# A change to a kernel

A Trainium2 kernel in raw Bass for eight cores. Each change is traced through the code before it is run; then its result is given, and at the end why.

## The inputs

From the reference program:

~~~python
D_MODEL = 1024
BATCH = 8
SEQ = 4096
DEPTH = 1
GRID_W = 64
EPS = 1e-6
ATTN_HEADS = 8
ATTN_KV_HEADS = 2
ATTN_HEAD_DIM = 64
ATTN_WIDTH = ATTN_HEADS * ATTN_HEAD_DIM
KV_WIDTH = ATTN_KV_HEADS * ATTN_HEAD_DIM
Q_BLOCK = 128
ROPE_THETA = 10000.0
MLSTM_HEADS = 4
MLSTM_HEAD_DIM = 128
MLSTM_WIDTH = MLSTM_HEADS * MLSTM_HEAD_DIM
MLSTM_CHUNK = 64
CONV_WIDTH = 5
N_GATES = 4 * MLSTM_HEADS
FORGET_BIAS_LO = 3.0
FORGET_BIAS_HI = 6.0
MIX_WIDTH = ATTN_WIDTH + MLSTM_WIDTH
IN_PROJ_WIDTH = ATTN_WIDTH + 2 * KV_WIDTH + 4 * MLSTM_WIDTH + N_GATES
FFN_HIDDEN = 256 * ((8 * D_MODEL + 3 * 256 - 1) // (3 * 256))
def setup_inputs(seed: int = 0) -> dict:
    key = jax.random.key(seed)
    ks = jax.random.split(key, 18)
    nrm = lambda k, shape, s: jax.random.normal(k, shape, jnp.float32) * s
    gain = lambda k, shape: 1.0 + nrm(k, shape, 0.02)
    f_bias = jnp.linspace(FORGET_BIAS_LO, FORGET_BIAS_HI, MLSTM_HEADS, dtype=jnp.float32)
    gate_offset = jnp.zeros((4, MLSTM_HEADS), jnp.float32).at[1].set(f_bias).at[3].set(f_bias)
    gate_b = (nrm(ks[10], (DEPTH, 4, MLSTM_HEADS), 0.1) + gate_offset).reshape(DEPTH, N_GATES)
    return {
        'x': nrm(ks[0], (BATCH, SEQ, D_MODEL), 1.0),
        'c': nrm(ks[1], (BATCH, D_MODEL), 1.0),
        'w_ada': nrm(ks[2], (DEPTH, D_MODEL, 6 * D_MODEL), D_MODEL ** -0.5),
        'b_ada': nrm(ks[3], (DEPTH, 6 * D_MODEL), 0.02),
        'norm_mix_g': gain(ks[4], (DEPTH, D_MODEL)),
        'w_in': nrm(ks[5], (DEPTH, D_MODEL, IN_PROJ_WIDTH), D_MODEL ** -0.5),
        'q_norm_g': gain(ks[6], (DEPTH, ATTN_HEAD_DIM)),
        'k_norm_g': gain(ks[7], (DEPTH, ATTN_HEAD_DIM)),
        'conv_w': nrm(ks[8], (DEPTH, CONV_WIDTH, 2 * MLSTM_WIDTH), CONV_WIDTH ** -0.5),
        'conv_b': nrm(ks[9], (DEPTH, 2 * MLSTM_WIDTH), 0.02),
        'gate_b': gate_b,
        'mlstm_norm_g': gain(ks[11], (DEPTH, MLSTM_WIDTH)),
        'w_out': nrm(ks[12], (DEPTH, MIX_WIDTH, D_MODEL), MIX_WIDTH ** -0.5),
        'norm_ffn_g': gain(ks[13], (DEPTH, D_MODEL)),
        'w_gate': nrm(ks[14], (DEPTH, D_MODEL, FFN_HIDDEN), D_MODEL ** -0.5),
        'w_up': nrm(ks[15], (DEPTH, D_MODEL, FFN_HIDDEN), D_MODEL ** -0.5),
        'w_down': nrm(ks[16], (DEPTH, FFN_HIDDEN, D_MODEL), FFN_HIDDEN ** -0.5),
        'final_norm_g': gain(ks[17], (D_MODEL,)),
    }
~~~

## The kernel

This version passes the check below. Parts that the changes do not touch are left out, as marked.

~~~python
import math
from contextlib import ExitStack
import numpy as np
import concourse.bass as bass
import concourse.mybir as mybir
from concourse.bass_utils import run_bass_kernel_spmd
F32 = mybir.dt.float32
BF16 = mybir.dt.bfloat16
AF = mybir.ActivationFunctionType
ALU = mybir.AluOpType
AX = mybir.AxisListType
S = 4096
D = 1024
NT = 32
NB = 8
NJ = 22
EPS = 1e-6
def build():
    nc = bass.Bass("TRN2", target_bir_lowering=False)
    pe, act, dve, pool, sp = nc.tensor, nc.scalar, nc.vector, nc.gpsimd, nc.sync
    def din(name, shape, dt=F32):
        return nc.dram_tensor(name, list(shape), dt, kind="ExternalInput").ap()
    x_d = din("x", [S, D])
    cT_d = din("cT", [128, 8])
    wada_d = din("w_ada", [12, 128, 8, 512])
# ... lines 26 to 28 left out
    win_d = din("w_in", [128, 8, 2832])
# ... lines 30 to 39 left out
    wd_d = din("w_down", [128, NJ, 1024])
    fng_d = din("fngb", [128, 1024])
    ident_d = din("ident", [128, 128])
    triu_d = din("triu", [128, 128])
    tril_d = din("tril", [128, 128])
# ... lines 45 to 53 left out
    wg_s = nc.dram_tensor("wg_s", [NJ * 128, 1024], BF16).ap()
    wu_s = nc.dram_tensor("wu_s", [NJ * 128, 1024], BF16).ap()
    with ExitStack() as es:
        def sb(stack, name, shape, dt):
            return stack.enter_context(nc.sbuf_tensor("s_" + name, list(shape), dt))
        def sem(name):
            return es.enter_context(nc.semaphore(name))
        def sems(name, n):
            return [sem("%s%d" % (name, i)) for i in range(n)]
        psall = es.enter_context(nc.psum_tensor("psall", [128, 4096], F32))
        psall_b = psall.bitcast(BF16)
        ps = [psall[:, i * 512:(i + 1) * 512] for i in range(8)]
# ... lines 66 to 71 left out
        masku = sb(es, "masku", [128, 128], BF16)
        maskl = sb(es, "maskl", [128, 128], BF16)
# ... lines 74 to 90 left out
        mrow = sb(es, "mrow", [1, 512], F32)
        wo = sb(es, "wo", [128, 8, 1024], BF16)
# ... lines 93 to 98 stand in the diff
        ada_row, ada_mrow, ada_col, ada_mod = (sem(n) for n in ("ada_row", "ada_mrow", "ada_col", "ada_mod"))
        mk_s = sem("mk_s")
        def pe_ada_row(n, wbuf, bank):
            for k in range(8):
                mm = pe.matmul(bank[0:1, :], cond[:, k:k + 1], wbuf[:, k, :], start=(k == 0), stop=(k == 7))
            mm.then_inc(ada_row, 1)
        def pe_ada_col(n, bank):
            pe.wait_ge(ada_mrow, n + 1)
            for q in range(4):
                mm = pe.matmul(bank[:, q:q + 1], mrow[0:1, q * 128:(q + 1) * 128], ones_f[0:1, 0:1], start=True, stop=True)
# ... lines 109 to 120 left out
        with ExitStack() as pm:
            KT = sb(pm, "KT", [128, S], BF16)
            Vaug = sb(pm, "Vaug", [128, NT, 2, 64], BF16)
# ... lines 124 to 132 left out
            with ExitStack() as p1:
                win = sb(p1, "win", [128, 8, 2832], BF16)
# ... lines 135 to 155 left out
                qk_st = [sb(p1, "qk_st%d" % i, [128, 512], BF16) for i in range(4)]
# ... lines 157 to 164 stand in the diff
                pe_q, pe_kv, act_qk, pool_kv, pool_t, pool_rs = (sem(n) for n in ("pe_q", "pe_kv", "act_qk", "pool_kv", "pool_t", "pool_rs"))
                dve_r, dve_qn, pe_qkT, act_T = (sem(n) for n in ("dve_r", "dve_qn", "pe_qkT", "act_T"))
                pe_fm, act_fm, pe_v, dve_v, pe_conv, act_conv = (sem(n) for n in ("pe_fm", "act_fm", "pe_v", "dve_v", "pe_conv", "act_conv"))
                pool_edge, dve_dg, dve_ones = sem("pool_edge"), sem("dve_dg"), sem("dve_ones")
# ... lines 169 to 186 left out
                def sp_stage1():
# ... lines 188 to 200 left out
                    def load_trig(b):
                        if b >= 2:
                            sp.wait_ge(dve_r, 36 * (b - 1))
                        sp.dma_start(out=cos_t[b % 2][:], in_=cos_d[:, 4 * b:4 * b + 4, :]).then_inc(trig_in[b % 2], 16)
                        sp.dma_start(out=sin_t[b % 2][:], in_=sin_d[:, 4 * b:4 * b + 4, :]).then_inc(trig_in[b % 2], 16)
# ... lines 206 to 209 left out
                    def store_conv(n):
# ... lines 211 to 223 stand in the diff
                        if tb == NB:
# ... lines 225 to 230 left out
                        if tb < NB:
                            sp.wait_ge(dve_v, 4 * tb + 4)
                            if tb + 2 < NB:
                                load_trig(tb + 2)
                            for h in range(4):
                                sp.dma_start(out=vm_s[h][:, 4 * tb:4 * tb + 4, :], in_=v_st[tb % 2][:, h]).then_inc(v_out[tb % 2], 16)
                            for o in range(4):
                                sp.wait_ge(act_fm, 12 * tb + 9 + o)
# ... lines 239 to 247 stand in the diff
                        pool.wait_ge(act_sq, 4 * b + 4)
                        pool.tensor_scalar(rstd[:, sl], ssp[:, sl], 1.0 / D, EPS, op0=ALU.mult, op1=ALU.add).then_inc(pool_xs, 1)
# ... lines 250 to 263 stand in the diff
                    for p in range(NT):
                        i, tb, ti = p % 3, p // 4, p % 4
                        pool.wait_ge(act_qk, 2 * p + 2)
                        pool.tensor_copy(Vaug[:, p], qkf[i][:, 640:768].rearrange("p (g d) -> p g d", g=2)).then_inc(pool_kv, 1)
                        pool.tensor_tensor(out=GT[:, p, :], in0=qkf[i][:, 768:784], in1=gateb[:], op=ALU.add).then_inc(pool_kv, 1)
                        pool.wait_ge(dve_r, 9 * p + 3)
                        pool.tensor_scalar(ss10[i][:], ss10[i][:], 1.0 / 64, EPS, op0=ALU.mult, op1=ALU.add).then_inc(pool_t, 1)
                        pool.wait_ge(pool_t, p + 1)
                        pool.tensor_tensor(out=ss10[i][:], in0=ss10[i][:], in1=nhalf[:, 0:10], op=ALU.pow).then_inc(pool_rs, 1)
                        if ti == 1 and tb:
# ... lines 274 to 277 left out
                                pool.wait_ge(pe_conv, 8 * (tb - 1))
# ... lines 279 to 284 stand in the diff
                    pe.wait_ge(const_pool, 16)
                    pe.wait_ge(dve_const, 4)
                    pe.wait_ge(cond_done, 1)
                    def turn_x(b, u):
                        bank = psb[u] if b == 0 else psb[0]
                        pe.wait_ge(dve_xn, 4 * b + 4)
                        if b:
                            pe.wait_ge(dve_hT, 2 * (4 * b + u))
                        for kk in range(2):
                            k = 2 * u + kk
                            for i in range(4):
# ... lines 296 to 309 stand in the diff
                        if p:
# ... lines 311 to 314 left out
                    def feature(tb, f):
# ... lines 316 to 318 left out
                        for k in range(8):
                            mm = pe.matmul(ps[4 + n % 2][:, :], win[:, k, FMC + f * 128:FMC + (f + 1) * 128], hT[tb % 2][:, k, :], start=(k == 0), stop=(k == 7))
# ... lines 321 to 337 left out
                    for tb in range(NB):
                        pe.wait_ge(dve_hT, 8 * (tb + 1))
                        for ti in range(4):
# ... lines 341 to 346 left out
                            for k in range(8):
                                mm = pe.matmul(ps[2][:, :], hT[tb % 2][:, k, tsl], win[:, k, 0:512], start=(k == 0), stop=(k == 7))
# ... lines 349 to 351 left out
                            for k in range(8):
                                mm = pe.matmul(ps[3][:, 0:272], hT[tb % 2][:, k, tsl], win[:, k, 512:784], start=(k == 0), stop=(k == 7))
                            mm.then_inc(pe_kv, 1)
# ... lines 355 to 360 stand in the diff
                                pe.wait_ge(win_in[2], 16)
# ... lines 362 to 369 stand in the diff
                                for f in ((), (0, 1), (2, 3, 4, 5, 6), (7,))[ti]:
# ... lines 371 to 379 stand in the diff
                    for f in range(4, 8):
                        conv(8 * (NB - 1) + f)
                    turn_qk(NT - 1)
                def act_stage1():
                    act.wait_ge(c_in, 16)
                    act.activation(out=cond[:], in_=cTt[:], func=AF.Silu).then_inc(cond_done, 1)
                    def square(tt):
                        act.wait_ge(x_in[tt % 4], 16 * (tt // 4 + 1))
                        if tt:
                            act.wait_ge(act_sq, tt)
                        act.activation(out=junkp[:], in_=xp[tt % 4][:], func=AF.Square, accum_out=ssp[:, tt:tt + 1]).then_inc(act_sq, 1)
                    def turned(p):
# ... lines 392 to 396 left out
                        act.copy(out=KT[:, p * 128:(p + 1) * 128], in_=psb[1][:, 512:640]).then_inc(act_T, 1)
                    def conv(n):
# ... lines 399 to 401 left out
                            act.wait_ge(v_out[0], 64 * (NB // 2))
# ... lines 403 to 409 stand in the diff
                        for ti in range(4):
# ... lines 411 to 416 left out
                            act.copy(out=qkf[i][:, 0:512], in_=ps[2][:, :]).then_inc(act_qk, 1)
                            act.wait_ge(pe_kv, p + 1)
                            act.copy(out=qkf[i][:, 512:784], in_=ps[3][:, 0:272]).then_inc(act_qk, 1)
                            if ti < 2:
                                for f in range(4 * ti, 4 * ti + 4):
# ... lines 422 to 427 left out
                                    act.copy(out=raw[tb % 2][:, f, 2:514], in_=ps[4 + n % 2][:, :]).then_inc(act_fm, 1)
                            if p >= 2:
                                turned(p - 2)
# ... lines 431 to 438 stand in the diff
                            act.wait_ge(pe_fm, n + 1)
                            if tb:
                                act.wait_ge(so_out[o], 16 * tb)
                            act.activation(out=so_st[o][:], in_=ps[4 + n % 2][:, :], func=AF.Sigmoid).then_inc(act_fm, 1)
# ... lines 443 to 448 left out
                def dve_stage1():
# ... lines 450 to 464 left out
                    def turned_x(b, u):
                        bank = psb[u] if b == 0 else psb[0]
                        dve.wait_ge(pe_xT, 4 * b + u + 1)
                        for kk in range(2):
                            k = 2 * u + kk
                            dve.tensor_scalar(hT[b % 2][:, k, :], bank[:, kk * 512:(kk + 1) * 512], scale1[:, k:k + 1], sh1[:, k:k + 1],
                                              op0=ALU.mult, op1=ALU.add).then_inc(dve_hT, 1)
# ... lines 472 to 487 left out
                    dve_ada_col(0, ps[5])
                    norm_x(0)
                    for n in range(1, 4):
                        dve_ada_row(n, ps[4])
                        dve_ada_col(n, ps[5])
                    dve_mk_scale(scale1, 8, gmixT, 0)
                    dve.wait_ge(mk_s, 2)
                    for u in range(4):
                        turned_x(0, u)
                    dve.wait_ge(rope_in, 80)
# ... lines 498 to 504 stand in the diff
                            for f in range(8):
                                for k5 in range(5):
                                    dve.tensor_scalar(Dg[:, f, k5, :], ident[:], convw[:, f, k5:k5 + 1], None, op0=ALU.mult).then_inc(dve_dg, 1)
# ... lines 508 to 511 left out
                        dve.tensor_tensor(out=sqb[:], in0=qk, in1=qk, op=ALU.mult).then_inc(dve_r, 1)
                        dve.tensor_tensor(out=qg[:], in0=qk, in1=g10[:], op=ALU.mult).then_inc(dve_r, 1)
# ... lines 514 to 520 left out
                        for a in range(2):
                            cosa = cos_t[tb % 2][:, ti, a * 16:(a + 1) * 16].unsqueeze(1).unsqueeze(1).broadcast_to([128, 10, 2, 16])
                            sina = sin_t[tb % 2][:, ti, a * 16:(a + 1) * 16].unsqueeze(1).unsqueeze(1).broadcast_to([128, 10, 2, 16])
                            dve.tensor_tensor(out=v5(tcs[:])[:, :, a], in0=v5(qg[:])[:, :, a], in1=cosa, op=ALU.mult).then_inc(dve_r, 1)
                            dve.tensor_tensor(out=v5(tsn[:])[:, :, a], in0=v5(qg[:])[:, :, a], in1=sina, op=ALU.mult).then_inc(dve_r, 1)
                        dve.wait_ge(dve_r, r0 + 7)
                        dve.tensor_tensor(out=v5(qk)[:, :, :, 0, :], in0=v5(tcs[:])[:, :, :, 0, :], in1=v5(tsn[:])[:, :, :, 1, :], op=ALU.subtract).then_inc(dve_r, 1)
                        dve.tensor_tensor(out=v5(qk)[:, :, :, 1, :], in0=v5(tcs[:])[:, :, :, 1, :], in1=v5(tsn[:])[:, :, :, 0, :], op=ALU.add).then_inc(dve_r, 1)
                        if p:
# ... lines 530 to 537 stand in the diff
                g2b = sb(p2, "g2b", [128, 1024], F32)
                fngb = sb(p2, "fngb", [128, 1024], F32)
                mb = sb(p2, "mb", [128, 8, 512], BF16)
                xt5 = sb(p2, "xt5", [128, 2048], F32)
# ... lines 542 to 546 left out
                wa2 = xt5.bitcast(BF16)[:, :].rearrange("p (k n) -> p k n", k=8)
# ... lines 548 to 572 left out
                wa2_in, out_in, bw_in, sig_in = sem("wa2_in"), sems("out_in", 3), sems("bw_in", 3), sems("sig_in", 2)
                den_w, den_r, rec_w, rec_r = (sem(n) for n in ("den_w", "den_r", "rec_w", "rec_r"))
                yst_out, y4_out, wcast = sems("yst_out", 2), sems("y4_out", 2), sem("wcast")
                dve_dsb, dve_dsum = sem("dve_dsb"), sem("dve_dsum")
                pe_S, act_exp, pe_PV, dve_osb, dve_rec, pool_yst = (sem(n) for n in ("pe_S", "act_exp", "pe_PV", "dve_osb", "dve_rec", "pool_yst"))
# ... lines 578 to 584 stand in the diff
                NS, T0, NI = 512, 4, 160
                third = {-1: ("kt_b", 0)}
# ... lines 587 to 647 left out
                def sp_stage2():
# ... lines 649 to 692 left out
                    for T in range(NS):
# ... lines 694 to 705 left out
                        if T == 330:
                            sp.wait_ge(gv_out, 32)
                            sp.dma_start(out=g1b[:], in_=gv_s[0:1, :].broadcast_to([128, 1024])).then_inc(g1_in, 16)
                            sp.dma_start(out=g2b[:], in_=gv_s[1:2, :].broadcast_to([128, 1024])).then_inc(fng_in, 16)
                            sp.dma_start(out=fngb[:], in_=fng_d).then_inc(fng_in, 16)
                        if T == 350:
                            sp.wait_ge(ada_row, 12)
                            for i in range(2):
                                sp.dma_start(out=xt5[:, i * 1024:(i + 1) * 1024], in_=x_d[i * 128:(i + 1) * 128, :]).then_inc(x5_in[i], 16)
                        if T == 462:
                            for i in range(2):
# ... lines 717 to 722 stand in the diff
                        if kind == "first" and I % 8 == 4:
# ... lines 724 to 738 left out
                def pool_stage2():
# ... lines 740 to 749 left out
                    def states(I):
                        w, i, out, fw, bw = of_item(I)
                        if fw:
# ... lines 753 to 756 left out
                            pool.tensor_scalar(Cf[:, (i + 1) % 4, :], Pf[i % 2][:], EG[:, 0, i, j:j + 1], 0.0, op0=ALU.mult, op1=ALU.add).then_inc(pool_cf, 1)
                        if bw:
# ... lines 759 to 762 left out
                            pool.tensor_scalar(Cb[w % 2][:, c - 1, :], Pb[i % 2][:], EG[:, 1, c, w:w + 1], 0.0, op0=ALU.mult, op1=ALU.add).then_inc(pool_cb, 1)
                    pool.wait_ge(pe_fm, 12 * NB)
                    for part in range(4):
                        load_wa(4, part)
# ... lines 767 to 772 stand in the diff
                            load_wo(T // 8 - 48)
# ... lines 774 to 776 left out
                        if kind == "third" and 1 <= I % 8 <= 4 and third.get(I // 8 * 8, ("", 0))[0] == "ada_row" and I // 8 + 2 < 12:
# ... lines 778 to 790 left out
                def pe_stage2():
# ... lines 792 to 898 left out
                    def first_proj(m):
                        hf_, k = m // 8, m % 8
                        if m == 0:
                            pe.wait_ge(wo_in, 64)
                            pe.wait_ge(mb_in, 16)
                            pe.wait_ge(dve_y4, 16)
                        if m == 8:
                            pe.wait_ge(dve_osb, 31)
# ... lines 907 to 913 stand in the diff
                    scores(1)
                    pe.wait_ge(act_conv, 8 * NB)
                    pe.wait_ge(act_gate, 3)
                    for d, tri in ((0, triu), (1, tril)):
                        pe.matmul(ps[7 - d][:, 0:128], tri[:], LP[:, d].rearrange("p c h -> p (c h)"), start=True, stop=True).then_inc(pe_gate, 1)
                    pe.wait_ge(act_fm, 12 * NB)
                    pe.matmul(ps[5][:, 0:256], ones_f[:], LP[:].rearrange("p d c h -> p (d c h)"), start=True, stop=True).then_inc(pe_gate, 1)
                    scores(2)
                    for T in range(NS):
# ... lines 923 to 964 left out
                def dve_stage2():
# ... lines 966 to 1013 left out
                    def third_step(I):
# ... lines 1015 to 1017 left out
                        if kind == "kt_b":
                            j, c0 = n // 4, 8 * (3 - n % 4)
# ... lines 1020 to 1024 left out
                        elif kind == "kt_f":
                            og = n - 4
                            j, c0 = og // 4, 8 * (og % 4)
# ... lines 1028 to 1043 left out
                    def finish(I):
# ... lines 1045 to 1062 left out
                        elif part == 1:
                            dve.tensor_tensor(out=hb[:], in0=H[:, :, 1, 0:128], in1=rr[:, :, 1:2].broadcast_to([128, 8, 128]), op=ALU.mult).then_inc(dve_fin, 1)
                        elif part == 2:
                            dve.wait_ge(dve_fin, f0 + 7)
                            dve.tensor_tensor(out=hf[:], in0=hf[:], in1=hb[:], op=ALU.add).then_inc(dve_fin, 1)
                        elif part == 4:
                            dve.wait_ge(pool_hq, 3 * og + 1)
                            dve.tensor_reduce(out=ssh[:], in_=hb[:], axis=AX.X, op=ALU.add).then_inc(dve_fin, 1)
                        elif part == 5:
                            dve.wait_ge(pool_hq, 3 * og + 3)
                            if og:
# ... lines 1074 to 1079 stand in the diff
                            dve_mk_scale(scale2, 32, gffnT, 1)
                        if T >= 16 and T % 16 == 7:
                            reciprocals(T // 16 - 1)
                        if T >= T0 - 1:
# ... lines 1084 to 1089 left out
                                third_step(I)
                            if fin_item(T) is not None:
# ... lines 1092 to 1107 stand in the diff
                xn = [Vflat[:, i * 1024:(i + 1) * 1024] for i in range(4)]
                wd_in = sem("wd_in")
                wg_in, wu_in, ot_out = sems("wg_in", 4), sems("wu_in", 4), sems("ot_out", 2)
# ... lines 1111 to 1118 stand in the diff
                        eng.wait_ge(y4_out[i], 16 * 8)
                sq_order = [(5, t) for t in range(4)]
                for tb in range(NB):
# ... lines 1122 to 1127 left out
                            sq_order.append((6, 4 * tb + ti))
# ... lines 1129 to 1159 stand in the diff
                        for n in range(max(4, NJ * tb), NJ * (tb + 1)):
                            load_w(n)
                        if tb + 1 < NB:
                            load_mix(tb + 1)
                            for ti in range(4):
                                load_x5(4 * tb + 4 + ti)
                def pool_stage5():
                    def rstd5(tt):
                        pool.wait_ge(act_sq5, sq_place[(5, tt)] + 1)
                        pool.tensor_scalar(ss[:, tt:tt + 1], ss[:, tt:tt + 1], 1.0 / D, EPS, op0=ALU.mult, op1=ALU.add).then_inc(pool_n5, 1)
                        pool.wait_ge(pool_n5, 2 * tt + 1)
                        pool.tensor_tensor(out=ss[:, tt:tt + 1], in0=ss[:, tt:tt + 1], in1=nhalf[:, 0:1], op=ALU.pow).then_inc(pool_n5, 1)
                    def rstd6(tt):
                        pool.wait_ge(act_sq5, sq_place[(6, tt)] + 1)
                        pool.tensor_scalar(ss3[:, tt:tt + 1], ss3[:, tt:tt + 1], 1.0 / D, EPS, op0=ALU.mult, op1=ALU.add).then_inc(pool_n6, 1)
                        pool.wait_ge(pool_n6, 2 * tt + 1)
                        pool.tensor_tensor(out=ss3[:, tt:tt + 1], in0=ss3[:, tt:tt + 1], in1=nhalf[:, 0:1], op=ALU.pow).then_inc(pool_n6, 1)
# ... lines 1177 to 1187 stand in the diff
                        if kind == 5:
                            rstd5(tt)
# ... lines 1190 to 1197 left out
                def pe_stage5():
                    def out_proj(tt):
# ... lines 1200 to 1202 left out
                        for hf_ in range(2):
                            if tt >= 4:
                                bank = 7 - hf_
                                pe.wait_ge(dve_r1, 3 * (tt - 1) + hf_ + 1)
                            else:
                                bank = (7, 4)[hf_] if tt == 2 else (6, 5)[hf_]
# ... lines 1209 to 1277 left out
                def act_stage5():
                    def square(kind, tt):
                        src = x1[:, (tt // 4) % 2, tt % 4, :] if kind == 5 else x2t[tt % 2][:]
                        m = sq_place[(kind, tt)]
                        if kind == 5:
                            act.wait_ge(dve_r1, 3 * tt + 3)
                        else:
                            act.wait_ge(dve_x2, 3 * tt + 3)
                        if m:
                            act.wait_ge(act_sq5, m)
                        act.activation(out=junk[:], in_=src, func=AF.Square, accum_out=(ss if kind == 5 else ss3)[:, tt:tt + 1]).then_inc(act_sq5, 1)
# ... lines 1289 to 1299 left out
                    for tb in range(NB):
                        for j in range(NJ):
                            n = NJ * tb + j
                            act.wait_ge(pe_g, n + 1)
                            if n >= 2:
                                act.wait_ge(dve_hid, n - 1)
                            act.activation(out=sg[n % 2][:], in_=ps[2 * (j % 2)][:, :], func=AF.Silu).then_inc(act_sg, 1)
                        for kind, tt in sq_order[4:]:
                            if (kind == 5 and tt // 4 == tb + 1) or (kind == 6 and tt // 4 == tb):
# ... lines 1309 to 1327 stand in the diff
                            dve.wait_ge(pe_xT5, tt // 4 * 4)
                        dve.tensor_scalar(xn[tt % 4][:], x1[:, (tt // 4) % 2, tt % 4, :], ss[:, tt:tt + 1], None, op0=ALU.mult).then_inc(dve_xn5, 1)
                    def turned(b):
                        for u in (1, 3):
                            dve.wait_ge(pe_xT5, 4 * b + u + 1)
                            for kk in range(2):
                                k = 2 * u + kk
                                dve.tensor_scalar(h2T[:, k, :], psb[u][:, kk * 512:(kk + 1) * 512], scale2[:, k:k + 1], sh2[:, k:k + 1],
                                                  op0=ALU.mult, op1=ALU.add).then_inc(ev5_dve, 1)
                    def gated(tt, hf_):
                        hs = slice(hf_ * 512, (hf_ + 1) * 512)
                        dve.wait_ge(pe_d, 2 * tt + hf_ + 1)
                        if tt < 2 and hf_ == 0:
                            dve.wait_ge(pool_yst, 32)
                            dve.wait_ge(den_w, 64 * 32)
                        elif hf_ == 0:
                            dve.wait_ge(ot_out[tt % 2], 16 * (tt // 2))
                        dve.tensor_tensor(out=x2t[tt % 2][:, hs], in0=ps[4 + hf_][:, :], in1=g2b[:, hs], op=ALU.mult).then_inc(dve_x2, 1)
                    def residual2(tt):
                        dve.wait_ge(dve_x2, 3 * tt + 2)
                        dve.tensor_tensor(out=x2t[tt % 2][:], in0=x2t[tt % 2][:], in1=x1[:, (tt // 4) % 2, tt % 4, :], op=ALU.add).then_inc(dve_x2, 1)
                    def final(tt):
# ... lines 1350 to 1357 stand in the diff
                        norm1(tt)
# ... lines 1359 to 1361 left out
                    dve.wait_ge(fng_in, 32)
                    for tb in range(NB):
                        for j in range(NJ):
                            n = NJ * tb + j
                            dve.wait_ge(act_sg, n + 1)
                            dve.wait_ge(pe_u, n + 1)
# ... lines 1368 to 1467 left out
~~~

## The check

Each version is built for the chip and then run in the instruction-level simulator with its race detector on. The run must end, and the outputs must be finite and agree with the reference within bounds. A version can fail by a data race, a semaphore race, a deadlock, NaN or inf, wrong values, a read of memory that it has not written, or a refusal by the build. The simulator fills memory that was never written with NaN and refuses most reads of bytes that still belong to an earlier tile. The race detector takes semaphore waits and drains, with what follows from them, as order. Queue order serves between TensorE's matmuls and transposes, except in the row-tile case below; on another engine it does not order a compute instruction's write after an earlier compute instruction's read, whatever the distance. It also counts as data races, when nothing orders them, two engines on one PSUM bank and 32-partition quadrant, reads included; two matmuls from different row tiles of one tiling mode into one bank and quadrant; and two Pool instructions in which different Q7 cores both read or both write the same 16 partitions, the cores being counted from each operand's start partition. A wait on an engine's compute instruction covers its earlier compute instructions. Most reads of SBUF or PSUM bytes last written under another tensor's name are refused, padding included.

## Change 1, to the kernel above

~~~diff
--- before.py
+++ after.py
@@ -93,6 +93,7 @@
         wo_in, gv_out = sem("wo_in"), sem("gv_out")
         sh1, sh2 = modT[:, 0:8], modT[:, 24:32]
         const_pool = sem("const_pool")
+        mask_in = sem("mask_in")
         const_sp = sem("const_sp")
         dve_const = sem("dve_const")
         cond_done = sem("cond_done")
@@ -157,8 +158,9 @@
                 so_st = [sb(p1, "so_st%d" % i, [128, 512], BF16) for i in range(4)]
                 v_st = [sb(p1, "v_st%d" % i, [128, 4, 4, 129], BF16) for i in range(2)]
                 wa = [raw[i][:].rearrange("p a b -> p (a b)")[:, 0:4096].rearrange("p (k n) -> p k n", k=8) for i in range(2)]
+                wa += [KT[:].rearrange("p (k n) -> p k n", k=8), Vaug[:].rearrange("p c g d -> p (c g d)").rearrange("p (k n) -> p k n", k=8)]
                 QC, FMC, VMC = 0, 784, 2320
-                wa_in, win_in, x_in = sems("wa_in", 2), sems("win_in", 4), sems("x_in", 4)
+                wa_in, win_in, x_in = sems("wa_in", 4), sems("win_in", 5), sems("x_in", 4)
                 c_in, rope_in, trig_in = sem("c_in"), sem("rope_in"), sems("trig_in", 2)
                 qk_out, so_out, v_out, q_out = sems("qk_out", 4), sems("so_out", 4), sems("v_out", 2), sems("q_out", 2)
                 act_sq, pool_xs, dve_xn, pe_xT, dve_hT = (sem(n) for n in ("act_sq", "pool_xs", "dve_xn", "pe_xT", "dve_hT"))
@@ -211,13 +213,14 @@
                         sp.wait_ge(act_conv, n + 1)
                         sp.dma_start(out=qk_s[n % 8][:, (n // 8) * 512:(n // 8 + 1) * 512], in_=conv_st(n)).then_inc(qk_out[n % 4], 16)
                     load_trig(0)
-                    load_trig(1)
                     sp.dma_start(out=g10[:], in_=g10_d).then_inc(rope_in, 16)
                     sp.dma_start(out=gateb[:], in_=gateb_d).then_inc(rope_in, 16)
                     sp.dma_start(out=triu[:], in_=triu_d).then_inc(rope_in, 16)
                     sp.dma_start(out=tril[:], in_=tril_d).then_inc(rope_in, 16)
                     sp.dma_start(out=mng[:], in_=mng_d).then_inc(rope_in, 16)
+                    sp.wait_ge(win_in[1], 16)
                     load_x(1)
+                    load_trig(1)
                     for tb in range(NB + 1):
                         if tb + 2 < NB:
                             load_x(tb + 2)
@@ -239,9 +242,10 @@
                                 sp.dma_start(out=so_s[o][:, tb * 512:(tb + 1) * 512], in_=so_st[o][:]).then_inc(so_out[o], 16)
                 def pool_stage1():
                     pool.dma_start(out=ident[:], in_=ident_d).then_inc(const_pool, 16)
-                    for n in range(2):
+                    for n in range(4):
                         pool.dma_start(out=wa[n], in_=wada_d[n]).then_inc(wa_in[n], 16)
-                    pool.dma_start(out=win[:, :, 0:784], in_=win_d[:, :, 0:784]).then_inc(win_in[0], 16)
+                    for i, (c0, c1) in enumerate(((0, 784), (784, 1296), (2320, 2832), (1296, 1808), (1808, 2320))):
+                        pool.dma_start(out=win[:, :, c0:c1], in_=win_d[:, :, c0:c1]).then_inc(win_in[i], 16)
                     pool.wait_ge(dve_const, 4)
                     def x_rstd(b):
                         sl = slice(4 * b, 4 * b + 4)
@@ -250,14 +254,8 @@
                         pool.wait_ge(pool_xs, 2 * b + 1)
                         pool.tensor_tensor(out=rstd[:, sl], in0=rstd[:, sl], in1=nhalf[:, 0:4], op=ALU.pow).then_inc(pool_xs, 1)
                     x_rstd(0)
-                    for n in range(2, 4):
-                        pool.wait_ge(ada_row, n - 1)
-                        pool.dma_start(out=wa[n % 2], in_=wada_d[n]).then_inc(wa_in[n % 2], 16)
-                    for i, (c0, c1) in enumerate(((784, 1808), (2320, 2832), (1808, 2320))):
-                        pool.dma_start(out=win[:, :, c0:c1], in_=win_d[:, :, c0:c1]).then_inc(win_in[i + 1], 16)
-                    pool.dma_start(out=masku[:], in_=triu_d).then_inc(const_pool, 16)
-                    pool.dma_start(out=maskl[:], in_=tril_d).then_inc(const_pool, 16)
-                    x_rstd(1)
+                    pool.dma_start(out=masku[:], in_=triu_d).then_inc(mask_in, 16)
+                    pool.dma_start(out=maskl[:], in_=tril_d).then_inc(mask_in, 16)
                     pool.wait_ge(rope_in, 80)
                     pool.wait_ge(ada_row, 4)
                     pool.memset(raw[0][:, :, 0:2], 0.0).then_inc(pool_edge, 1)
@@ -279,6 +277,8 @@
                             pool.tensor_copy(now[:, :, 0:2], old[:, :, 512:514]).then_inc(pool_edge, 1)
                             if tb == NB - 1:
                                 pool.memset(now[:, :, 514:516], 0.0).then_inc(pool_edge, 1)
+                        if p == 0:
+                            x_rstd(1)
                         if ti == 3 and tb + 2 < NB:
                             x_rstd(tb + 2)
                 def pe_stage1():
@@ -296,14 +296,15 @@
                                 tr = pe.transpose(bank[:, kk * 512 + i * 128:kk * 512 + (i + 1) * 128], xnp[i][:, k * 128:(k + 1) * 128], ident[:])
                         tr.then_inc(pe_xT, 1)
                     for n in range(4):
-                        pe.wait_ge(wa_in[n % 2], 16 * (n // 2 + 1))
+                        if n == 2:
+                            for u in range(4):
+                                turn_x(0, u)
+                        pe.wait_ge(wa_in[n], 16)
                         if n:
                             pe.wait_ge(ada_mod, n)
-                        pe_ada_row(n, wa[n % 2], ps[4])
+                        pe_ada_row(n, wa[n], ps[4])
                         pe_ada_col(n, ps[5])
                     pe.wait_ge(ada_mod, 4)
-                    for u in range(4):
-                        turn_x(0, u)
                     def turn_qk(p):
                         i = p % 3
                         pe.wait_ge(dve_qn, p + 1)
@@ -355,6 +356,8 @@
                             if p == 0:
                                 pe.wait_ge(win_in[1], 16)
                             if ti < 2:
+                                if p == 1:
+                                    pe.wait_ge(win_in[3], 16)
                                 for f in range(4):
                                     feature(tb, 4 * ti + f)
                             if p == 0:
@@ -362,8 +365,8 @@
                             values(p)
                             if p >= 2:
                                 turn_qk(p - 2)
-                            if tb + 1 < NB:
-                                turn_x(tb + 1, ti)
+                            if tb + 1 < NB and (tb or ti):
+                                turn_x(tb + 1, ti if tb else ti - 1)
                             if tb:
                                 if tb == 1 and ti == 1:
                                     pe.wait_ge(dve_dg, 40)
@@ -371,9 +374,11 @@
                                     conv(8 * (tb - 1) + f)
                             if ti == 3:
                                 if tb == 0:
-                                    pe.wait_ge(win_in[3], 16)
+                                    pe.wait_ge(win_in[4], 16)
                                 for f in range(8, 12):
                                     feature(tb, f)
+                                if tb == 0:
+                                    turn_x(1, 3)
                     for f in range(4):
                         conv(8 * (NB - 1) + f)
                     turn_qk(NT - 2)
@@ -403,7 +408,7 @@
                         elif 4 <= n < 8 * NB - 4:
                             act.wait_ge(qk_out[n % 4], 16 * (n // 4))
                         act.activation(out=conv_st(n), in_=ps[6 + m % 2][:, :], func=AF.Silu, bias=convb[:, n % 8:n % 8 + 1]).then_inc(act_conv, 1)
-                    for tt in range(8):
+                    for tt in range(4):
                         square(tt)
                     act.wait_ge(const_sp, 80)
                     for tb in range(NB):
@@ -431,8 +436,11 @@
                             if tb:
                                 for f in ((), (0, 1), (2, 3, 4, 5, 6), (7,))[ti]:
                                     conv(8 * (tb - 1) + f)
+                            if p == 0:
+                                for i2 in range(4):
+                                    square(4 + i2)
                             if tb + 2 < NB:
-                                for i2 in ((), (0,), (1, 2), (3,))[ti]:
+                                for i2 in (((), (0,), (1, 2), (3,)) if tb else ((), (), (0, 1), (2, 3)))[ti]:
                                     square(4 * (tb + 2) + i2)
                         for o in range(4):
                             n = 12 * tb + 8 + o
@@ -498,7 +506,7 @@
                     for p in range(NT):
                         i, tb, ti = p % 3, p // 4, p % 4
                         r0 = 9 * p
-                        if ti == 0 and tb + 1 < NB:
+                        if (ti == 0 and tb or p == 1) and tb + 1 < NB:
                             norm_x(tb + 1)
                         if p == 2:
                             dve.wait_ge(const_pool, 16)
@@ -530,8 +538,10 @@
                             scale_qk(p - 1)
                         if ti < 2:
                             values(p)
-                        if tb + 1 < NB:
-                            turned_x(tb + 1, ti)
+                        if tb + 1 < NB and (tb or ti):
+                            turned_x(tb + 1, ti if tb else ti - 1)
+                        if p == 3:
+                            turned_x(1, 3)
                     scale_qk(NT - 1)
             with ExitStack() as p2:
                 g1b = sb(p2, "g1b", [128, 1024], F32)
@@ -578,7 +588,7 @@
                 pe_kt, dve_kt, pe_p1, dve_sm, dve_sf, dve_sb = (sem(n) for n in ("pe_kt", "dve_kt", "pe_p1", "dve_sm", "dve_sf", "dve_sb"))
                 pool_cf, pool_cb, pe_num, dve_raw = (sem(n) for n in ("pool_cf", "pool_cb", "pe_num", "dve_raw"))
                 dve_fin, pool_hq, pe_yt, dve_y4 = (sem(n) for n in ("dve_fin", "pool_hq", "pe_yt", "dve_y4"))
-                mb_in, g1_in, fng_in, x5_in = sem("mb_in"), sem("g1_in"), sem("fng_in"), sems("x5_in", 2)
+                mb_in, g1_in, fng_in, x5_in = sem("mb_in"), sem("g1_in"), sem("fng_in"), sems("x5_in", 4)
                 pe_den = sem("pe_den")
                 FP = 495
                 FB, FBb = ps[7], psb[7]
@@ -717,6 +727,13 @@
                                 sp.wait_ge(yst_out[i], 16 * 2)
                             sp.wait_ge(y4_out[0], 16 * 7)
                             sp.dma_start(out=mb[:], in_=mixv[:, :, 0:512]).then_inc(mb_in, 16)
+                        if T == 497:
+                            sp.wait_ge(wcast, 16 * 44)
+                            wait_M_left(sp)
+                            for n in range(4):
+                                load_w(n)
+                            for tt in range(2, 4):
+                                load_x5(tt)
                         if T < T0:
                             continue
                         kind, I = fill_at(T)
@@ -767,6 +784,11 @@
                     for T in range(T0, NS):
                         if T >= 16 and T % 16 == 14:
                             scale_y(T // 16 - 1)
+                        if T == 498:
+                            pool.wait_ge(wcast, 16 * 44)
+                            wait_M_left(pool)
+                        if 498 <= T < 509:
+                            load_wd(T - 498)
                         if T % 8 == 5 and 4 <= T // 8 < 48:
                             cast_ffn(T // 8 - 4)
                         if T % 8 == 5 and 48 <= T // 8 < 52:
@@ -907,7 +929,7 @@
                         mm = pe.matmul(ps[7 - 3 * hf_][:, :], mb[:, k, 0:128], wo[:, k, hf_ * 512:(hf_ + 1) * 512], start=(k == 0), stop=(k == 7))
                         if k == 7:
                             mm.then_inc(pe_o, 1)
-                    pe.wait_ge(const_pool, 48)
+                    pe.wait_ge(mask_in, 32)
                     pe.wait_ge(act_T, 2 * NT)
                     scores(0)
                     pe.wait_ge(act_qk, 2 * NT)
@@ -1074,6 +1096,9 @@
                                 dve.wait_ge(pe_yt, og)
                             dve.tensor_tensor(out=hn[:], in0=hf[:], in1=ssh[:].unsqueeze(2).broadcast_to([128, 8, 128]), op=ALU.mult).then_inc(dve_fin, 1)
                     for T in range(NS):
+                        if T == NS - 1:
+                            wait_M_left(dve)
+                            residual1(0)
                         if T % 16 == 15:
                             out_copies(T // 16)
                         if T == 300:
@@ -1092,16 +1117,16 @@
                                 finish(fin_item(T))
                 pA.close()
                 p5 = p2.enter_context(ExitStack())
-                wdT = sb(p5, "wdT", [128, NJ, 1024], BF16)
+                hid = sb(p5, "hid", [128, NJ, 512], BF16)
                 wgt = [sb(p5, "wgt%d" % i, [128, 1024], BF16) for i in range(4)]
                 wut = [sb(p5, "wut%d" % i, [128, 1024], BF16) for i in range(4)]
                 x1 = sb(p5, "x1", [128, 2, 4, 1024], F32)
-                hid = sb(p5, "hid", [128, NJ, 512], BF16)
+                wdT = sb(p5, "wdT", [128, NJ, 1024], BF16)
                 junk = sb(p5, "junk5", [128, 1024], BF16)
                 sg = [sb(p5, "sg%d" % i, [128, 512], F32) for i in range(2)]
                 ss = sb(p5, "ss5", [128, NT], F32)
                 ss3 = sb(p5, "ss35", [128, NT], F32)
-                xt = [xt5[:, i * 1024:(i + 1) * 1024] for i in range(2)]
+                xt = [xt5[:, i * 1024:(i + 1) * 1024] for i in range(2)] + [x1[:, 1, i, :] for i in range(2, 4)]
                 x2t = [Osb2, dsb2]
                 h2T = KT[:].rearrange("p (k t) -> p k t", k=8)
                 Vflat = Vaug[:].rearrange("p c g d -> p (c g d)")
@@ -1111,8 +1136,7 @@
                 pe_g, pe_u, act_sg, dve_hid = sem("pe_g"), sem("pe_u"), sem("act_sg"), sem("dve_hid")
                 pe_o, dve_r1, act_sq5, pool_n5, dve_xn5, pe_xT5 = (sem(n) for n in ("pe_o", "dve_r1", "act_sq5", "pool_n5", "dve_xn5", "pe_xT5"))
                 ev5_act, ev5_dve, pe_d, dve_x2, pool_n6, dve_ot = (sem(n) for n in ("ev5_act", "ev5_dve", "pe_d", "dve_x2", "pool_n6", "dve_ot"))
-                def wait_A_left(eng):
-                    eng.wait_ge(pe_den, NS)
+                def wait_M_left(eng):
                     eng.wait_ge(dve_y4, 16)
                     eng.wait_ge(pool_hq, 48)
                     for i in range(2):
@@ -1129,31 +1153,31 @@
                     if tb + 1 < NB:
                         sq_order.append((6, 4 * tb + 3))
                 sq_place = {u: m for m, u in enumerate(sq_order)}
+                def x_slot(tt):
+                    return tt if tt < 4 else tt % 2
+                def x_at(tt):
+                    return xt[x_slot(tt)]
+                def load_x5(tt):
+                    if tt >= 4:
+                        sp.wait_ge(dve_r1, 3 * (tt - (2 if tt >= 6 else 4)) + 3)
+                    sp.dma_start(out=x_at(tt), in_=x_d[tt * 128:(tt + 1) * 128, :]).then_inc(x5_in[x_slot(tt)], 16)
+                def load_wd(q):
+                    pool.dma_start(out=wdT[:, q * 2:q * 2 + 2, :], in_=wd_d[:, q * 2:q * 2 + 2, :]).then_inc(wd_in, 16)
+                def load_w(n):
+                    j = n % NJ
+                    if n >= 4:
+                        sp.wait_ge(pe_g, n - 3)
+                    sp.dma_start(out=wgt[n % 4][:], in_=wg_s[j * 128:(j + 1) * 128, :]).then_inc(wg_in[n % 4], 16)
+                    if n >= 4:
+                        sp.wait_ge(pe_u, n - 3)
+                    sp.dma_start(out=wut[n % 4][:], in_=wu_s[j * 128:(j + 1) * 128, :]).then_inc(wu_in[n % 4], 16)
                 def sp_stage5():
-                    def load_w(n):
-                        j = n % NJ
-                        if n >= 4:
-                            sp.wait_ge(pe_g, n - 3)
-                        sp.dma_start(out=wgt[n % 4][:], in_=wg_s[j * 128:(j + 1) * 128, :]).then_inc(wg_in[n % 4], 16)
-                        if n >= 4:
-                            sp.wait_ge(pe_u, n - 3)
-                        sp.dma_start(out=wut[n % 4][:], in_=wu_s[j * 128:(j + 1) * 128, :]).then_inc(wu_in[n % 4], 16)
                     def load_mix(tb):
                         sp.wait_ge(pe_o, 8 * tb)
                         if tb == 1:
                             for i in range(2):
                                 sp.wait_ge(yst_out[i], 16 * 16)
                         sp.dma_start(out=mb[:], in_=mixv[:, :, tb * 512:(tb + 1) * 512]).then_inc(mb_in, 16)
-                    def load_x5(tt):
-                        sp.wait_ge(dve_r1, 3 * (tt - 2) + 3)
-                        sp.dma_start(out=xt[tt % 2][:], in_=x_d[tt * 128:(tt + 1) * 128, :]).then_inc(x5_in[tt % 2], 16)
-                    wait_A_left(sp)
-                    for n in range(2):
-                        load_w(n)
-                    for tt in range(2, 4):
-                        load_x5(tt)
-                    for n in range(2, 4):
-                        load_w(n)
                     spread_rec(31)
                     store_y(31)
                     for tb in range(NB):
@@ -1177,11 +1201,8 @@
                     def store(tt):
                         pool.wait_ge(dve_ot, tt + 1)
                         pool.dma_start(out=out_d[tt * 128:(tt + 1) * 128, :], in_=x2t[tt % 2][:]).then_inc(ot_out[tt % 2], 16)
-                    wait_A_left(pool)
-                    for q in range(11):
-                        pool.dma_start(out=wdT[:, q * 2:q * 2 + 2, :], in_=wd_d[:, q * 2:q * 2 + 2, :]).then_inc(wd_in, 16)
-                        if 1 <= q < 5:
-                            rstd5(q - 1)
+                    for tt in range(4):
+                        rstd5(tt)
                     scale_y(31)
                     stored = 0
                     for kind, tt in sq_order[4:]:
@@ -1309,19 +1330,19 @@
                                 if kind == 6 and tt % 4 == 3 and tb + 1 < NB:
                                     turned(tb + 1)
                                 square(kind, tt)
+                def residual1(tt):
+                    xb, ti = (tt // 4) % 2, tt % 4
+                    if tt == 0:
+                        dve.wait_ge(g1_in, 16)
+                    for hf_ in range(2):
+                        hs = slice(hf_ * 512, (hf_ + 1) * 512)
+                        dve.wait_ge(pe_o, 2 * tt + hf_ + 1)
+                        bank = 7 - hf_ if tt >= 4 else (7, 6, 7, 6)[tt] if hf_ == 0 else (4, 5, 4, 5)[tt]
+                        dve.tensor_tensor(out=x1[:, xb, ti, hs], in0=ps[bank][:, :], in1=g1b[:, hs], op=ALU.mult).then_inc(dve_r1, 1)
+                    dve.wait_ge(dve_r1, 3 * tt + 2)
+                    dve.wait_ge(x5_in[x_slot(tt)], 16 * (tt // 2) if tt >= 4 else 16)
+                    dve.tensor_tensor(out=x1[:, xb, ti, :], in0=x1[:, xb, ti, :], in1=x_at(tt), op=ALU.add).then_inc(dve_r1, 1)
                 def dve_stage5():
-                    def residual1(tt):
-                        xb, ti = (tt // 4) % 2, tt % 4
-                        if tt == 0:
-                            dve.wait_ge(g1_in, 16)
-                        for hf_ in range(2):
-                            hs = slice(hf_ * 512, (hf_ + 1) * 512)
-                            dve.wait_ge(pe_o, 2 * tt + hf_ + 1)
-                            bank = 7 - hf_ if tt >= 4 else (7, 6, 7, 6)[tt] if hf_ == 0 else (4, 5, 4, 5)[tt]
-                            dve.tensor_tensor(out=x1[:, xb, ti, hs], in0=ps[bank][:, :], in1=g1b[:, hs], op=ALU.mult).then_inc(dve_r1, 1)
-                        dve.wait_ge(dve_r1, 3 * tt + 2)
-                        dve.wait_ge(x5_in[tt % 2], 16 * (tt // 2 + 1))
-                        dve.tensor_tensor(out=x1[:, xb, ti, :], in0=x1[:, xb, ti, :], in1=xt[tt % 2][:], op=ALU.add).then_inc(dve_r1, 1)
                     def norm1(tt):
                         dve.wait_ge(pool_n5, 2 * tt + 2)
                         if tt >= 4:
@@ -1350,8 +1371,6 @@
                         dve.wait_ge(pool_n6, 2 * tt + 2)
                         dve.scalar_tensor_tensor(out=x2t[tt % 2][:], in0=x2t[tt % 2][:], scalar=ss3[:, tt:tt + 1], in1=fngb[:],
                                                  op0=ALU.mult, op1=ALU.mult).then_inc(dve_ot, 1)
-                    wait_A_left(dve)
-                    residual1(0)
                     for tt in range(4):
                         if tt < 3:
                             residual1(tt + 1)
~~~

### Trace

1. Hunks in order.
- `mask_in` is a new semaphore.
- `wa` gains views of KT and Vaug; `wa_in` becomes 4 and `win_in` 5.
- SP: `load_trig(1)` goes after `load_x(1)`, behind `win_in[1]`.
- Pool: four `w_ada` loads and five `win` loads come first, masks count on `mask_in`, and `x_rstd(1)` moves to p = 0.
- PE: `turn_x(0, u)` sits between ada rows 1 and 2; `win_in[3]` and `win_in[4]` waits; turns of block 1 shift by one ti.
- ACT: squares 4..7 move to p = 0, and those of block 2 shift.
- DVE: `norm_x(1)` at p = 1, `turned_x` shifts.
- Stage 2: `x5_in` becomes 4; early `load_w`, `load_x5`, `load_wd` at T 497 and 498; `mask_in` 32; `residual1(0)` at T = 511.
- Stage 5: tiles reordered with `hid` first; `xt` gains two x1 slots; `wait_M_left` drops `pe_den`; helpers hoisted.

2. New `wa` views. KT holds 4096 bf16 per partition, and Vaug 32·2·64 = 4096, so both fit 8·512. The loads cast fp32 to bf16 on the Pool queue, which the Trainium skill says casting requires. PE reads each after `pe.wait_ge(wa_in[n], 16)`. Do later writers collide? Vaug's first copy on Pool follows `pool.wait_ge(ada_row, 4)`, which covers row 3's matmuls. KT's first write is in `turned(0)` on ACT; its wait lines are left out, but it copies the result of PE's `turn_qk`, which PE issues after every ada row, so a wait on that result covers them. Bytes are written under their own names.

3. `win` chunks. Features 0..3 take columns 784..1295 (`win_in[1]`), 4..7 take 1296..1807 (`win_in[3]`, awaited at p = 1), 8..11 take 1808..2319 (`win_in[4]`, awaited at ti = 3). Values take 2320..2831, with `win_in[2]` at p = 0. Every chunk is awaited before its reader. Each sem has one DMA, so 16 is the full count.

4. Early turns of block 0. PE at n = 2 waits `dve_xn` 4. DVE runs `dve_ada_col(0)`, then `norm_x(0)`, then n = 1, so row 1 on PE is preceded by those norms already; no cycle. The turns write banks 0..3 while ada uses 4 and 5. DVE evacuates through `pe_xT`; the main loop starts after `dve_hT` 8.

5. Can block 1 deadlock? ACT at p = 0 copies qkf and features 0..3, then runs squares 4..7, which need `load_x(1)`; SP issues it after `win_in[1]`, whose Pool DMA has no wait ahead of it. Pool at p = 0 needs `act_qk` 2 and `dve_r` 3, then `x_rstd(1)` needs `act_sq` 8. DVE finishes p = 0 without anything from block 1, and at p = 1 `norm_x(1)` needs that rstd. PE at p = 0 skips the turn and at p = 1 waits `dve_xn` 8. No edge runs backward. ACT's squares 8, 9 come at ti = 2 and 10, 11 at ti = 3, after `norm_x(1)` has freed the x slots; Pool's `x_rstd(2)` at p = 3 needs `act_sq` 12. Order of `pool_xs` stays b = 0, 1, 2.

6. Turn counts. PE emits u = 0, 1, 2 at p = 1, 2, 3, and u = 3 after features 8..11. The wait `2 * (4 * b + u)` is 8, 10, 12, 14; DVE adds two per u in the same order. At p = 3 DVE runs u = 2 and then u = 3, waiting `pe_xT` 8. PE's features before that need ACT's evacuations, and ACT needs nothing from DVE's p = 4. Block 1 then starts at `dve_hT` 16. A middle block, tb = 4, keeps the old order, and at tb = 7 no turn is made. This closes.

7. `const_pool` now ends at 16: PE stage 1 and DVE wait 16, and the stage 2 wait became `mask_in` 32, the sum of two DMAs. No printed line waits 48.

8. x5 counts. For tt = 0..3, each slot has one load and waits 16. For tt = 4, slot 0 has its second load: 16·2 = 32. For tt = 6: 48. For tt = 31, slot 1: one load plus 14 more (tt = 5..31 odd) gives 240 = 16·15. Reuse: `load_x5(4)` waits `dve_r1` 3, `load_x5(5)` 6, `load_x5(6)` 15, the last reader each time. Slots 2 and 3 are x1[:, 1, 2..3]; residual1(6) overwrites x1[:, 1, 2] after DVE waits on later `dve_r1` counts, so the read by residual1(2) is ordered.

9. Early weight loads. `wcast` 16·44 matches 44 casts at T//8 = 4..47, so `wg_s` and `wu_s` are written. `load_w(0..3)` has no wait of its own; stage 5 starts at n = 4, so none is loaded twice. `load_wd` at T = 498..508 gives q = 0..10, 11 loads as before. Can SP or Pool block themselves? `wait_M_left` needs `dve_y4` 16, `pool_hq` 48 and `y4_out` 128 each. PE's `first_proj(0)`, in a phase that `FP = 495` suggests, already needs `dve_y4` 16, which in turn needs the last `pool_hq`. Where the last y4 store is issued is in left-out lines; nothing printed puts it after T = 497.

10. Does removing `pe_den` NS expose attention tiles? `hid` takes 22·512·2 = 22528 bytes at the start; wgt, wut, x1 and wdT follow. `hid` and `sg` are written only behind gate matmuls that PE issues after the attention. The early writers are wgt, wut, x1 and wdT, then junk and ss once `dve_r1` reaches 3. The allocations of pA are left out, so whether live exp tiles lie within the first 22528 bytes cannot be checked; the reorder is consistent with that, and no printed line contradicts it.

11. `residual1(0)` at T = 511 runs before `out_copies(31)`. It needs `pe_o` 2, whose m = 8 matmul waits `dve_osb` 31; out_copies 0..30 run by T = 495, so 31 is reached if each adds one. Banks 7 and 4 match `ps[7 - 3*hf_]`. `x5_in[0]` and `g1_in` were issued at T = 350 and 330. Helpers are closures defined in the enclosing scope; the calls that run the stages fall in unprinted lines. `norm1` overwrites Vaug only after stage 2's DVE loop, whose `out_copies(31)` follows the last PV.

12. Weighing: stage 1 closes on printed lines. The riskiest new access is the T = 497/498 load into wgt, x1 and wdT while attention still runs; it is held by `wait_M_left`, `wcast` and the placement of `hid` first. A race there, or a self-wait on `y4_out`, remains possible but unsupported. The forecast is a pass.

Verdict before the run: it passes the check (chance of passing: 72 in 100).

### Result

The version passed the check. It also gave the right result on a Trainium2 chip.

## Why change 1 passed

A near version failed with a semaphore race:

~~~text
SemaphoreRace: Pool (I-26918) increments semaphore 103:const_pool from 16 to 32 and is not ordered after PE (I-43)'s wait for it >= 16, which can be met by Pool (I-26903) (incremented it to 16) and also by this update: on hardware the wait may pass after either.
~~~

From that version to this one:

~~~diff
--- before.py
+++ after.py
@@ -94,4 +94,5 @@
         sh1, sh2 = modT[:, 0:8], modT[:, 24:32]
         const_pool = sem("const_pool")
+        mask_in = sem("mask_in")
         const_sp = sem("const_sp")
         dve_const = sem("dve_const")
@@ -254,6 +255,6 @@
                         pool.tensor_tensor(out=rstd[:, sl], in0=rstd[:, sl], in1=nhalf[:, 0:4], op=ALU.pow).then_inc(pool_xs, 1)
                     x_rstd(0)
-                    pool.dma_start(out=masku[:], in_=triu_d).then_inc(const_pool, 16)
-                    pool.dma_start(out=maskl[:], in_=tril_d).then_inc(const_pool, 16)
+                    pool.dma_start(out=masku[:], in_=triu_d).then_inc(mask_in, 16)
+                    pool.dma_start(out=maskl[:], in_=tril_d).then_inc(mask_in, 16)
                     pool.wait_ge(rope_in, 80)
                     pool.wait_ge(ada_row, 4)
@@ -929,5 +930,5 @@
                         if k == 7:
                             mm.then_inc(pe_o, 1)
-                    pe.wait_ge(const_pool, 48)
+                    pe.wait_ge(mask_in, 32)
                     pe.wait_ge(act_T, 2 * NT)
                     scores(0)
@@ -1340,6 +1341,6 @@
                         dve.tensor_tensor(out=x1[:, xb, ti, hs], in0=ps[bank][:, :], in1=g1b[:, hs], op=ALU.mult).then_inc(dve_r1, 1)
                     dve.wait_ge(dve_r1, 3 * tt + 2)
-                    dve.wait_ge(x5_in[tt % 4], 16 * (tt // 4 + 1))
-                    dve.tensor_tensor(out=x1[:, xb, ti, :], in0=x1[:, xb, ti, :], in1=xt[tt % 4][:], op=ALU.add).then_inc(dve_r1, 1)
+                    dve.wait_ge(x5_in[x_slot(tt)], 16 * (tt // 2) if tt >= 4 else 16)
+                    dve.tensor_tensor(out=x1[:, xb, ti, :], in0=x1[:, xb, ti, :], in1=x_at(tt), op=ALU.add).then_inc(dve_r1, 1)
                 def dve_stage5():
                     def norm1(tt):
~~~

In the kernel before the change, the mask loads stood on the Pool queue behind `pool.wait_ge(ada_row, n - 1)` for n = 2 and 3. Since `ada_row` is raised by PE after its `pe.wait_ge(const_pool, 16)`, the later increments of `const_pool` came after that wait. The change deletes the loop that held those waits, and `pool.wait_ge(ada_row, 4)` stands after the masks. What remains ahead of them, such as `x_rstd(0)`, depends on ACT and `dve_const`, not on PE having passed its wait.

Nor does anything printed ahead of them wait for the `ident` load. With the masks still on `const_pool`, PE's wait for 16 could therefore be met by the `ident` load or by a mask load. The near version's message names exactly this: Pool's update from 16 to 32 is not ordered after PE (I-43)'s wait. The passing version counts the masks on `mask_in`, so the printed increments leave only the `ident` load on `const_pool`, and stage 2 waits `pe.wait_ge(mask_in, 32)`, the full sum of two loads. The last hunk of that diff is a separate repair, which the message does not concern: with `x5_in[tt % 4]`, tt = 6 would wait for 32 on slot 2, which `load_x5` loads only once. The rule behind the message: an increment that a wait does not count but that could also meet it must be ordered after that wait or after the increments that the wait counts. The Trainium skill's DMA page gives the chip-side reason: engines finish independently, so two DMAs in flight on one semaphore can fill a count before the first has landed.

The trace in hindsight. The deciding place is step 7, but it closes `mask_in` by counts alone. It never says that the deleted `pool.wait_ge(ada_row, n - 1)` loop had ordered the mask increments after PE's wait, which is the order that the separate semaphore makes unnecessary. Step 12 instead names the T = 497/498 loads as the riskiest.

False in step 4: "DVE runs `dve_ada_col(0)`, then `norm_x(0)`, then n = 1, so row 1 on PE is preceded by those norms already". PE's row 1 waits only `wa_in[1]` and `ada_mod` 1; the first PE wait that can follow the norms is `pe.wait_ge(ada_mrow, n + 1)` in `pe_ada_col(1, ps[5])`, after row 1 and before the turns, which by its name is met by `dve_ada_row(1, ps[4])`, run after `norm_x(0)`. The conclusion that there is no cycle stands, since nothing that `norm_x(0)` waits for comes after the turns on PE: it follows `dve_ada_col(0)` and needs `x_rstd(0)`, which depends on ACT and `dve_const`.

Steps 9, 10 and 11 rested partly on left-out lines; the pass settles for the simulator the doubts there over early loads, tile placement and `residual1(0)`.

To carry over. When a change deletes a block of loads together with its waits, check whether those waits also kept later increments of a shared semaphore behind another engine's lower-valued wait; if so, the later loads need their own semaphore, or an order after that wait or after the increments it counts, or that wait must take the full sum of the loads.
